# A change to a kernel

A Trainium2 kernel in raw Bass. Each change is traced through the code before it is run; then its result is given, and at the end why.

## The inputs

From the reference program:

~~~python
D_MODEL = 1024
BATCH = 1
SEQ = 256
DEPTH = 1
DEC_BATCH = 8
DEC_SEQ = 4
PAST_LEN = 256
PAGE_SIZE = 128
HEAD_DIM = 64
MIX_WIDTH = D_MODEL
SB_WIDTH = MIX_WIDTH // 2
NSA_WIDTH = MIX_WIDTH - SB_WIDTH
H_SB = SB_WIDTH // HEAD_DIM
H_NSA = NSA_WIDTH // HEAD_DIM
KV_GROUPS = 2
HPG = H_NSA // KV_GROUPS
COMP_BLOCK = 32
COMP_STRIDE = 16
COMP_HID = 128
SEL_BLOCK = 64
TOP_N = 8
WINDOW = 512
Q_BLOCK = 128
PEER_HEADS = 8
N_KEYS = 128
N_EXPERTS = N_KEYS * N_KEYS
PEER_TOPK = 16
D_KEY = 256
TOK_CHUNK = 256
ALPHA = (2.0 * DEPTH) ** 0.25
BETA = (8.0 * DEPTH) ** -0.25
LN_EPS = 1e-5
NEG = -1e30
FORCE = 1e4
SCALE = HEAD_DIM ** -0.5
OFF_SBKV = SB_WIDTH
OFF_QB = 3 * SB_WIDTH
OFF_NSAKV = OFF_QB + NSA_WIDTH
OFF_WIN = OFF_NSAKV + 4 * KV_GROUPS * HEAD_DIM
OFF_GATE = OFF_WIN + 2 * KV_GROUPS * HEAD_DIM
IN_COLS = OFF_GATE + 3 * H_NSA
kernel_name = 'hybrid_stickbreak_nsa_peer_step'
_drawn_inputs = setup_inputs
def setup_inputs(seed: int = 0) -> dict:
    key = jax.random.key(seed)
    ks = jax.random.split(key, 20)
    nrm = lambda k, shape, scale: jax.random.normal(k, shape, jnp.float32) * scale
    n_pages = PAST_LEN // PAGE_SIZE
    n_used = DEC_BATCH * n_pages
    n_pool = n_used + max(1, n_used // 4)
    win_buf = min(WINDOW, PAST_LEN)
    page_table = jax.random.permutation(ks[0], n_pool)[:n_used].reshape(DEC_BATCH, n_pages).astype(jnp.int32)
    return {
        'x_prompt': nrm(ks[1], (BATCH, SEQ, D_MODEL), 1.0),
        'x_sample': nrm(ks[2], (DEC_BATCH, DEC_SEQ, D_MODEL), 1.0),
        'cache_sb_kv': nrm(ks[3], (DEPTH, n_pool, PAGE_SIZE, 2, H_SB, HEAD_DIM), 1.0),
        'cache_nsa_kv': nrm(ks[4], (DEPTH, n_pool, PAGE_SIZE, 4, KV_GROUPS, HEAD_DIM), 1.0),
        'cache_win_kv': nrm(ks[5], (DEPTH, DEC_BATCH, win_buf, 2, KV_GROUPS, HEAD_DIM), 1.0),
        'page_table': page_table,
        'w_in': nrm(ks[6], (DEPTH, D_MODEL, IN_COLS), D_MODEL ** -0.5),
        'cmp_pe': nrm(ks[7], (DEPTH, 2, COMP_BLOCK, HEAD_DIM), 0.1),
        'cmp_w1': nrm(ks[8], (DEPTH, 2, COMP_BLOCK, HEAD_DIM, COMP_HID), (COMP_BLOCK * HEAD_DIM) ** -0.5),
        'cmp_w2': nrm(ks[9], (DEPTH, 2, COMP_HID, HEAD_DIM), COMP_HID ** -0.5),
        'mix_norm_g': 1.0 + nrm(ks[10], (DEPTH, MIX_WIDTH), 0.02),
        'w_out': nrm(ks[11], (DEPTH, MIX_WIDTH, D_MODEL), BETA * MIX_WIDTH ** -0.5),
        'ln1_g': 1.0 + nrm(ks[12], (DEPTH, D_MODEL), 0.02),
        'ln1_b': nrm(ks[13], (DEPTH, D_MODEL), 0.02),
        'peer_w_q': nrm(ks[14], (DEPTH, D_MODEL, PEER_HEADS * D_KEY), D_MODEL ** -0.5),
        'peer_sub_keys': nrm(ks[15], (DEPTH, PEER_HEADS, 2, N_KEYS, D_KEY // 2), (D_KEY // 2) ** -0.5),
        'peer_u': nrm(ks[16], (DEPTH, N_EXPERTS, D_MODEL), D_MODEL ** -0.5),
        'peer_v': nrm(ks[17], (DEPTH, N_EXPERTS, D_MODEL), BETA),
        'ln2_g': 1.0 + nrm(ks[18], (DEPTH, D_MODEL), 0.02),
        'ln2_b': nrm(ks[19], (DEPTH, D_MODEL), 0.02),
    }
def setup_inputs(seed=0):
    import zlib
    import numpy as np
    out = dict(_drawn_inputs(seed))
    spreads = {}
    factors = {}
    for name, (base, spread) in spreads.items():
        noise = np.random.default_rng([zlib.crc32(name.encode()), seed]).standard_normal(out[name].shape)
        drawn = base * np.exp(spread * noise) if base else spread * noise
        out[name] = __import__('jax').numpy.asarray(drawn.astype(out[name].dtype))
    for name, factor in factors.items():
        out[name] = (out[name] * factor).astype(out[name].dtype)
    return out
~~~

## The kernel

This version passes the check below. Parts that the changes do not touch are left out, as marked.

~~~python
from contextlib import ExitStack
import numpy as np
import concourse.bass as bass
from concourse import mybir
F32 = mybir.dt.float32
F32R = mybir.dt.float32r
BF16 = mybir.dt.bfloat16
I32 = mybir.dt.int32
U32 = mybir.dt.uint32
ALU = mybir.AluOpType
ACT = mybir.ActivationFunctionType
AX = mybir.AxisListType.X
D = 1024
KD = D // 128
TP = 256
NB = 8
TS = 4
T = TP + NB * TS
DT = TP
# ... lines 20 to 26 left out
EPS = 1e-5
BIG = 1e30
NC_ = 15
NSEQ = 1 + NB
ZT = 23
KA, VA, QB, CK, SK, SV, WK, WV, GT = 4, 8, 12, 16, 18, 19, 20, 21, 22
NE = 128
TOPK = 16
# ... lines 35 to 41 stand in the diff
    return ((bits + 0x7fff + (bits >> 16 & 1)) >> 16).astype(np.uint16).view(np.float32)
def constants():
    c = {}
    s = np.arange(128)[:, None]
    t = np.arange(128)[None, :]
    c["ident"] = (s == t) * 1.0
    c["negtri"] = (s >= t) * -1.0
    c["negones"] = -np.ones((128, 128))
# ... lines 50 to 95 left out
    order, at, parts = {}, 0, []
    last = ["ident", "ones", "iota", "rowoff", "rowlen", "fold"]
    for name, a in sorted(c.items(), key=lambda x: x[0] not in last):
# ... lines 99 to 102 left out
CONST, CONST_ARRAY = constants()
NCONST = CONST_ARRAY.shape[1]
NLIVE = sum(CONST[n][1] for n in ("ident", "ones", "iota", "rowoff", "rowlen", "fold"))
def trunk(nc, xT, w_in, w_gate, w_out, w_q, keysT, uT, v, u_rows, w1, pe_cmp, w2, vecs, ln2_rows, cache_sb, cache_nsa,
# ... lines 107 to 109 left out
    with ctx:
# ... lines 111 to 113 left out
        def at(name, shape, where, dt=F32):
            return nc.alloc_sbuf_tensor_at(name, [shape[0]] + list(shape[1:]), dt, offset=base + 4 * where)
# ... lines 116 to 123 left out
        at_con = bump(max(NCONST, NLIVE + KD * T))
        con = at("con", [128, NCONST], at_con)
        vec = at("vec", [128, 5, KD], bump(5 * KD))
        pt = at("pt", [1, PAGES], bump(PAGES), I32)
        at_ring = bump(4 * D)
        ring = at("ring", [128, 4, D], at_ring)
        at_x = bump(KD * T)
        at_h = bump(KD * T)
        at_a = bump(NE * T)
        at_w1 = bump(4096)
# ... lines 134 to 140 left out
        vnat = at("vnat", [128, 3, 6, 128], at_h)
# ... lines 142 to 191 left out
        w1s = at("w1s", [128, 2, 16, 128], at_w1)
# ... lines 193 to 198 left out
        zrow = at("zrow", [128, 2, PAST + 32], at_ring + 3072)
        lss = at("lss", [128, 768], at_ring + 1536)
        sc_ = at("sc_", [128, 16, NC_], at_cmp + 4096)
        ptns = at("ptns", [32, 2, 256], at_w1 + 3072)
        ptcs = at("ptcs", [NC_, 256], at_w1 + 3584)
        ssc = at("ssc", [128, 2, NC_], at_w1 + 3840)
        sm = at("sm", [128, 160], at_w1 + 3872)
        pb = at("pb", [128, 4, 2, 384], at_w1)
        ptb = at("ptb", [128, 2, 2, 384], at_a + KD * T + 1024)
        ptss = at("ptss", [128, 2, 512], at_w1)
        os_ = at("os_", [128, 2, 128], at_w1 + 1536)
        h_hi = at("h_hi", [128, KD, T], at_h, F32R)
        h_lo = at("h_lo", [128, KD, T], at_con + NLIVE, F32R)
        E = [at_e + 2 * D * q for q in range(4)]
# ... lines 213 to 218 stand in the diff
        assert at_a + 6144 + 512 <= at_e
        r0 = at_e + 8 * D
        qT = at("qT", [128, 4, T], r0)
        r1 = r0 + 4 * T
        step = at("step", [128, 8 * TOPK, TOPK], r1, BF16)
        prod = at("prod", [128, 8 * TOPK, TOPK], r1 + 1024, BF16)
        dlt = at("dlt", [128, 8, 2, TOPK], r1 + 2048, BF16)
        rowlen = at("rowlen", [128, TOPK], r1 + 2176, BF16)
# ... lines 227 to 238 left out
        gates = at("gates", [128, NE, DT], at_a)
        h4 = at("h4", [128, KD, 4, 32], r3)
        hrow = at("hrow", [128, D], at_a + NE * DT + 3 * D)
        urow = at("urow", [128, 4, D], r3 + 2 * D)
        assert r3 + 6 * D <= at_a + NE * DT
        vrow = at("vrow", [128, 2, D], at_a + NE * DT)
        sacc = at("sacc", [128, D], at_a + NE * DT + 2 * D)
        assert NE * DT + 4 * D <= NE * T
        u_out = at("u_out", [128, 2, DT], at_x)
        slotT = at("slotT", [128, 3, DT], at_x + 2 * DT)
        one_a = at("one_a", [128, 2, 2, 128], at_x + 5 * DT)
        one_b = [at("one_b0", [128, 2, 128], at_x + 5 * DT + 512), at("one_b1", [128, 2, 128], rest)]
        assert at_x + 5 * DT + 768 <= at_x + 8 * T - 128
        y_hi = at("y_hi", [128, 2, DT], at_x, F32R)
        y_lo = at("y_lo", [128, 2, DT], at_x + 2 * T, F32R)
        a_in = at("a_in", [128, 4, DT], at_x + 4 * T)
        assert at_x + 8 * T <= at_h
# ... lines 256 to 259 left out
        ln2 = at("ln2", [128, 2, D], at_a)
        ztok = at("ztok", [128, 2, D], at_h)
        zsam = at("zsam", [32, D], at_a + 2 * D)
        AFTER = 12
        assert 3 * D <= AFTER * DT
        a_dram = nc.dram_tensor("activations", [NE, 128, DT], F32, kind="Internal").ap()
        ps = ctx.enter_context(nc.psum_tensor("ps", [128, 8, 512], F32))
# ... lines 267 to 269 left out
        def sem(name):
            return ctx.enter_context(nc.semaphore(name))
        con_in, small_in, pt_in, cmp_in, nsk_in, win_in, keys_in = map(
            sem, ("con_in", "small_in", "pt_in", "cmp_in", "nsk_in", "win_in", "keys_in"))
        x_in = [sem(f"x_in{q}") for q in range(4)]
        k_in = [sem(f"k_in{q}") for q in range(2)]
        v_in = [sem(f"v_in{q}") for q in range(2)]
        x_h, x_l, o_h, o_l = map(sem, ("x_h", "x_l", "o_h", "o_l"))
        full = [sem(f"ring_full{r}") for r in range(4)]
        gate_mm, z_sb, v_mm, v_sb, q_ready, cmp_ready, zero_done = map(sem, (
            "gate_mm", "z_sb", "v_mm", "v_sb", "q_ready", "cmp_ready", "zero_done"))
        cmp_laid, ch_mm, ch_sb, ckv_mm, ckv_sb = map(sem, ("cmp_laid", "ch_mm", "ch_sb", "ckv_mm", "ckv_sb"))
        sb_qk, sb_z, sb_ln, sb_sp, sb_tri, sb_arg, sb_w, sb_pv, sb_o = map(sem, (
            "sb_qk", "sb_z", "sb_ln", "sb_sp", "sb_tri", "sb_arg", "sb_w", "sb_pv", "sb_o"))
        ss_qk, ss_row, ss_t, ss_new, ss_ln, ss_sp, ss_tri, ss_arg, ss_w, ss_pv, ss_pick, ss_tok, ss_o = map(sem, (
            "ss_qk", "ss_row", "ss_t", "ss_new", "ss_ln", "ss_sp", "ss_tri", "ss_arg", "ss_w", "ss_pv", "ss_pick",
            "ss_tok", "ss_o"))
        nc_qk, nc_s, nc_e, nc_p = map(sem, ("nc_qk", "nc_s", "nc_e", "nc_p"))
        np_free = sem("np_free")
        rm_add, ln_s, ln_q, ln_mu, ln_mu2 = map(sem, ("rm_add", "ln_s", "ln_q", "ln_mu", "ln_mu2"))
        np_qk, np_s, np_e, np_p, np_t, np_pt, np_pv, np_o = map(sem, (
            "np_qk", "np_s", "np_e", "np_p", "np_t", "np_pt", "np_pv", "np_o"))
        ns_qk, ns_b, ns_r, ns_t, ns_s, ns_e, ns_p, ns_tb, ns_pt, ns_pv, ns_o = map(sem, (
            "ns_qk", "ns_b", "ns_r", "ns_t", "ns_s", "ns_e", "ns_p", "ns_tb", "ns_pt", "ns_pv", "ns_o"))
        rm_sq, rm_mm, rm_sd, rm_on = map(sem, ("rm_sq", "rm_mm", "rm_sd", "rm_on"))
        m_pre = sem("m_pre")
        ln_mm, ln_c, ln_sq, ln_v, ln_sd, ln_g, ln_h = map(sem, (
            "ln_mm", "ln_c", "ln_sq", "ln_v", "ln_sd", "ln_g", "ln_h"))
        h_h, h_l, q_sb, s_mm, s_sb = map(sem, ("h_h", "h_l", "q_sb", "s_mm", "s_sb"))
# ... lines 299 to 305 stand in the diff
        d_mm, ln2_in, z_var, z_sd, z_out = map(sem, ("d_mm", "ln2_in", "z_var", "z_sd", "z_out"))
        h4_ready, hr_mm, hr_sb, ix_ready, u_dot, s_act, v_acc, f_mm = map(sem, (
            "h4_ready", "hr_mm", "hr_sb", "ix_ready", "u_dot", "s_act", "v_acc", "f_mm"))
        ug_in = [sem(f"ug_in{r}") for r in range(4)]
        vg_in = [sem(f"vg_in{r}") for r in range(2)]
        dve_link, act_link = map(sem, ("dve_link", "act_link"))
        out_y, out_kv, out_win = map(sem, ("out_y", "out_kv", "out_win"))
        N_IN, N_OUT, N_Q = GT, KD, 16
        AT_OUT, AT_Q = N_IN, N_IN + N_OUT
        AT_U = AT_Q + N_Q
        AT_V = AT_U + NE
        def filled(n):
            return n % 4, 16 * (n // 4 + 1)
        U_ALONE = NE - DT // 8
        def place(n):
            return n % 4 if n < AT_U + U_ALONE else 4 + n % 2
        block = ctx.enter_context(nc.Block())
        @block.sync
        def _(sp):
# ... lines 325 to 341 left out
            def store(r, act_done, dst):
                sp.wait_ge(u_act, act_done)
                sp.dma_start(dst, u_out[:, r % 2, :]).then_inc(spill[r % 2], 16)
            for n in range(8):
                load(AT_U + n, uT[n])
                if n >= 6:
                    store(n, 4 + n - 5, a_dram[n - 6])
            with sp.Fori(2, NE // 4) as i:
                for r in range(4):
                    sp.wait_ge(part_lo[(AT_U + r) % 4], 2 * i + 2 * ((AT_U + r) // 4))
                    sp.dma_start(ring[:, (AT_U + r) % 4, :], tile(uT, i, r)).then_inc(full[(AT_U + r) % 4], 16)
                    store(r, 4 * i + r - 1, tile(a_dram, i - 2 + r // 2, (r + 2) % 4))
            for n in range(NE, NE + 6):
                if n < NE + 4:
                    load(AT_U + n, v[n - NE])
                if n == NE + 5:
                    for r in range(2):
                        sp.wait_ge(spill[r], 16 * 2)
                    sp.wait_ge(g_mm, 2 + DT // 2)
# ... lines 361 to 363 left out
            for r in range(2):
                sp.wait_ge(spill[r], 16 * NE // 2)
            def values_in(first, last):
                with sp.Fori(first, last) as i:
# ... lines 368 to 378 left out
            for tt in range(2):
                for half in range(2):
                    x = slice(half * 512, (half + 1) * 512)
# ... lines 382 to 387 left out
        def _(pool):
# ... lines 389 to 411 left out
            pool.wait_ge(w_mm, 2 * N_IN)
# ... lines 413 to 428 left out
            for n in range(AT_OUT, AT_OUT + 4):
                slot = n % 4
                pool.wait_ge(part_hi, 2 * (n + 1))
                nc.gpsimd.tensor_tensor(w_lo[slot][:, :], ring[:, slot, :], w_hi[slot][:, :].bitcast(F32),
                                        ALU.subtract).then_inc(part_lo[slot], 2)
# ... lines 434 to 442 left out
            def row_in(r, slot, added):
                if added is not None:
                    pool.wait_ge(v_acc, added)
                nc.gpsimd.indirect_dma_start(vrow[:, r % 2, :], None, v_rows, at_slot(slot)).then_inc(vg_in[r % 2], 16)
            row_in(0, 0, None)
            row_in(1, 1, None)
            pool.wait_ge(g_sb, 4 + DT // 4)
# ... lines 450 to 452 left out
        def _(pe):
            mm = nc.tensor.matmul
            ident = k("ident")
            pe.sem_inc(g_mm, 2)
            def parts(slot, hi_, lo_, c, bank, start, stop):
                block_ = slice(c * 128, (c + 1) * 128)
# ... lines 459 to 463 left out
            def project(slot, x, bank, lows, between=lambda kd: None, kds=range(KD), x_low=None, width=T):
                for kd in kds:
                    if x_low is not None:
                        pe.wait_ge(x_low, kd + 1)
                    if kd % 4 == 0:
                        pe.wait_ge(lows[0], lows[1 + kd // 4])
                    ins = parts(slot, x[0][:, kd, 0:width], x[1][:, kd, 0:width], kd, bank, kd == 0, kd == KD - 1)
                    if kd % 4 == 3:
                        ins.then_inc(w_mm, 1)
                    between(kd)
            def halves(i, n):
                return part_lo[n % 4], 2 * i + (2 * (n // 4) + 1), 2 * i + (2 * (n // 4) + 2)
            x_parts, o_parts, h_parts = (x_hi, x_lo), (o_hi, o_lo), (h_hi, h_lo)
# ... lines 477 to 657 left out
            def np_values(u):
# ... lines 659 to 665 left out
                for kt, q0, x in ((0, 0, slice(0, 256)), (1, 128, slice(256, 384))):
# ... lines 667 to 670 left out
            def ss_values(w, part):
                for b in range(4):
                    rows = slice(32 * b, 32 * b + 32)
# ... lines 674 to 738 left out
            for w in range(2):
# ... lines 740 to 742 left out
                for part in range(5):
                    p, br = part // 2, part % 2
                    for b in range(4 * w, 4 * w + 4):
                        out = ps[b % 4 * 32:b % 4 * 32 + 32, 4 + w, 0:128]
                        c = slice(p * 256 + b * 32, p * 256 + (b + 1) * 32)
# ... lines 748 to 758 left out
            def first_tiles(tiles, kds):
                for c in tiles:
                    project(place(AT_OUT + c), o_parts, 4 + c, halves(0, AT_OUT + c), kds=kds, x_low=o_l)
# ... lines 762 to 765 left out
            for c in range(4, KD):
                pe.wait_ge(m_pre, c - 3)
                project(place(AT_OUT + c), o_parts, c, halves(0, AT_OUT + c))
# ... lines 769 to 772 left out
            def scores(slot, key_tile, copied, free):
                pe.wait_ge(q_sb, copied)
                pe.wait_ge(s_sb, free)
                for tt, (t0, n) in enumerate(TOK):
                    p0 = 0 if tt < 2 else 32 * slot
                    ins = mm(ps[p0:p0 + n, 4 + slot, tt * 128:(tt + 1) * 128], qT[:, slot, t0:t0 + n], key_tile,
                             start=True, stop=True)
                ins.then_inc(s_mm, 1)
            for kd in range(KD):
                pe.wait_ge(h_h, kd + 1)
                for c in range(3):
                    if kd % 4 == 0:
                        lows = halves(0, AT_Q + c)
                        pe.wait_ge(lows[0], lows[1 + kd // 4])
                    slot, block_ = (AT_Q + c) % 4, slice(kd * 128, (kd + 1) * 128)
                    mm(ps[:, c, 0:T], w_hi[slot][:, block_], h_hi[:, kd, :], start=kd == 0, stop=False)
                    mm(ps[:, c, 0:T], w_lo[slot][:, block_], h_hi[:, kd, :], start=False, stop=False)
            for kd in range(KD):
                pe.wait_ge(h_l, kd + 1)
                for c in range(3):
                    ins = mm(ps[:, c, 0:T], w_hi[(AT_Q + c) % 4][:, kd * 128:(kd + 1) * 128], h_lo[:, kd, :],
# ... lines 794 to 799 stand in the diff
                pe.wait_ge(q_sb, c + 3)
                if c >= 1:
                    project((AT_Q + c + 2) % 4, h_parts, (c + 2) % 4, halves(0, AT_Q + c + 2))
            for r in range(4):
# ... lines 804 to 811 stand in the diff
                ins = mm(ps[:, 4 + c // 4, c % 4 * 128:(c % 4 + 1) * 128], h4[:, c, :, :], ident, start=True, stop=True)
            ins.then_inc(hr_mm, 1)
# ... lines 814 to 821 stand in the diff
            pe.wait_ge(hr_sb, 1)
            for c in range(3):
                for tt, (t0, n) in enumerate(TOK[0:2]):
                    ins = nc.tensor.transpose(ps[:, 4 + c, t0:t0 + n], pick[0:n, tt, c, :], ident[0:n, 0:n])
                ins.then_inc(rt_t, 1)
            experts_up(U_ALONE // 4 - 1, U_ALONE // 4)
            pe.wait_ge(rt_slot, 3)
            with pe.Fori(0, DT // 32) as i:
                for r in range(4):
                    def pair(kd):
                        if kd % 2 == 0:
                            return
                        q = kd // 2
                        pe.wait_ge(one_ready, 16 * i + (4 * r + q + 1))
                        if q % 2 == 0:
                            pe.wait_ge(g_sb, 8 * i + (2 * r + q // 2 + 1))
# ... lines 838 to 841 left out
                        ins.then_inc(g_mm, 1)
                    pe.wait_ge(u_act, 4 * i + (U_ALONE + r + 1))
                    project(4 + r % 2, h_parts, r, halves(i, AT_U + U_ALONE + r), pair, width=DT)
            pe.wait_ge(id_scaled, 1)
            for bank in range(4):
                tok = slice(bank // 2 * 128, bank // 2 * 128 + 128)
                pe.wait_ge(u_act, 4 + NE - 3 + bank)
                for part in (h_hi, h_lo):
                    for c in range(4):
                        ins = mm(ps[:, bank, c * 128:(c + 1) * 128], part[:, bank % 2 * 4 + c, tok].bitcast(F32),
                                 scaled_id[:, :], start=part is h_hi and c == 0, stop=False, skip_group_check=True)
            ins.then_inc(f_mm, 1)
            pe.wait_ge(g_sb, 4 + DT // 4)
            def experts_down(r, lows, ready, start, stop):
                pe.wait_ge(y_l, ready)
                slot = 4 + r % 2
                def part(tt, half):
                    x, tok = slice(half * 512, (half + 1) * 512), slice(tt * 128, (tt + 1) * 128)
                    hi, lo = y_hi[:, r % 2, tok], y_lo[:, r % 2, tok]
                    out = ps[:, 2 * tt + half, :]
                    mm(out, hi, w_hi[slot][:, x], start=start, stop=False, skip_group_check=True)
                    mm(out, lo, w_hi[slot][:, x], start=False, stop=False, skip_group_check=True)
                    return mm(out, hi, w_lo[slot][:, x], start=False, stop=stop, skip_group_check=True)
                if stop:
                    pe.wait_ge(lows[0], lows[2])
# ... lines 867 to 870 left out
                for half in range(2):
                    pe.wait_ge(lows[0], lows[1 + half])
                    part(0, half)
                    part(1, half).then_inc(w_mm, 1)
            for r in range(4):
                experts_down(r, halves(0, AT_V + r), r + 1, False, False)
            with pe.Fori(1, NE // 4 - 2) as i:
                for r in range(4):
                    experts_down(r, halves(i, AT_V + r), 4 * i + r + 1, False, False)
            pe.wait_ge(v_acc, SLOTS)
            for half in range(2):
                x = slice(half * 512, (half + 1) * 512)
# ... lines 883 to 885 left out
            for r in range(8):
                n = NE - 8 + r
                experts_down(r % 4, halves(0, AT_V + n), n + 1, False, r == 7)
        @block.scalar
        def _(act):
            A = nc.scalar.activation
# ... lines 892 to 896 left out
            def high(ring_slot, arrived, slot, half=None, used=None):
                act.wait_ge(full[ring_slot], arrived)
                if used is not None:
                    act.wait_ge(w_mm, used)
                x = slice(0, D) if half is None else slice(half * D // 2, (half + 1) * D // 2)
                nc.scalar.copy(w_hi[slot][:, x], ring[:, ring_slot, x]).then_inc(part_hi, 2 if half is None else 1)
            def high_of(n, used=None):
                high(*filled(n), place(n), used=used)
            act.sem_inc(z_sb, 4)
            high_of(0)
            for c in range(KD):
                act.wait_ge(x_in[c // 2], 16)
                nc.scalar.copy(x_hi[:, c, :], xTs[:, c, :]).then_inc(x_h, 1)
            for n in range(1, 4):
                high_of(n)
            for c in range(N_IN):
                act.wait_ge(w_mm, 2 * (c + 1))
                scaled = c // 4 in (0, QB // 4)
                A(zT[:, c, :], ps[:, c % 4, 0:T], ACT.Copy, scale=SCALE if scaled else 1.0).then_inc(z_sb, 1)
# ... lines 916 to 918 left out
            nc.scalar.copy(zT[0:24, GT, :], ps[0:24, 2, 0:T]).then_inc(z_sb, 1)
            log_and_exp = "natural_log_exp_and_others"
            nc.scalar.preload_act_table_set(log_and_exp)
            def natural(tt):
# ... lines 923 to 925 left out
                nc.scalar.copy(vnat[0:n, tt, 0:4, :], ps[0:n, a, :].rearrange("p (a b) -> p a b", b=128))
                nc.scalar.copy(vnat[0:n, tt, 4:6, :], ps[0:n, b, 0:256].rearrange("p (a b) -> p a b", b=128))
                if tt == 2:
                    nc.scalar.copy(knat[:, :], ps[0:n, b, 256:384])
                A(gnat[0:n, tt, :], ps[0:n, b, 384:408], ACT.Exp, scale=-1.0).then_inc(v_sb, 1)
            def sb_soft(p):
# ... lines 932 to 935 left out
                link(A(x, zb[:, p % 2, :, :], ACT.Abs))
                link(A(x, x, ACT.Exp, scale=-1.0))
                A(x, x, ACT.Ln, bias=1.0).then_inc(sb_ln, 1)
            def sb_exp(p):
                act.wait_ge(sb_arg, p + 1)
                A(zb[:, p % 2, :, :], zb[:, p % 2, :, :], ACT.Exp).then_inc(sb_w, 1)
            def hidden(j):
                act.wait_ge(ch_mm, j + 1)
                link(nc.scalar.copy(cb[:, j:j + 1], ps[:, 5 + j, 2 * NSEQ * NC_:2 * NSEQ * NC_ + 1]))
                A(hdn[:, j, :], ps[:, 5 + j, 0:2 * NSEQ * NC_], ACT.Gelu_apprx_tanh,
# ... lines 946 to 961 left out
            nc.scalar.copy(zss[:, 0:512], ps[:, 2, :])
            A(lss[:, 0:512], ps[:, 2, :], ACT.Abs)
            act.wait_ge(ckv_mm, 1)
            nc.scalar.copy(ckT[:, :, :], ps[:, 5, 0:NSEQ * NC_].rearrange("p (s n) -> p s n", n=NC_)).then_inc(ckv_sb, 1)
            act.wait_ge(ss_new, 1)
            link(A(lss[0:32, 512:768], zss[0:32, 512:768], ACT.Abs))
            parts = ((slice(0, 128), slice(0, 512)), (slice(0, 32), slice(512, 768)))
            for rows, c in parts:
                ins = A(lss[rows, c], lss[rows, c], ACT.Exp, scale=-1.0)
            link(ins)
            for rows, c in parts:
                ins = A(lss[rows, c], lss[rows, c], ACT.Ln, bias=1.0)
            ins.then_inc(ss_ln, 1)
            act.wait_ge(ckv_mm, 2)
            for m in range(3):
                w, row = ((4, 0), (4, 0), (1, 32))[m]
                ins = nc.scalar.copy(cv[:, 4 * m:4 * m + w, :], ps[row:row + NC_, (7, 6, 6)[m], 0:w * 128].rearrange(
                    "p (s n) -> p s n", n=128))
            ins.then_inc(ckv_sb, 1)
            def np_exp(u):
                act.wait_ge(np_s, u + 1)
                for g in range(2):
                    for tt, c in enumerate((slice(0, 128), slice(128, 384))):
                        y = (u % 2) * 16 + 2 * g + tt
                        ins = A(pb[:, u % 4, g, c], ps[:, 2 * (u % 2) + g, c], ACT.Exp, bias=sm[:, y:y + 1],
                                accum_out=sm[:, y + 4:y + 5])
                ins.then_inc(np_e, 1)
            def np_copy(u):
# ... lines 990 to 992 left out
                nc.scalar.copy(ptb[:, u % 2, :, :], ps[:, 4:6, 0:384])
                nc.scalar.copy(ptc[:, u % 2, :].rearrange("p (a b) -> p a b", b=128),
                               ps[0:NC_, 4:6, 384:512]).then_inc(np_pt, 1)
            def ss_exp():
                act.wait_ge(ss_arg, 1)
                for rows, c in parts:
                    ins = A(zss[rows, c], zss[rows, c], ACT.Exp)
                ins.then_inc(ss_w, 1)
            def ns_exp():
                act.wait_ge(ns_s, 1)
                for w in range(2):
                    for br in range(2):
                        y = 64 + 2 * br + w
                        A(spb[:, br, w, :], spb[:, br, w, :], ACT.Exp, bias=sm[:, y:y + 1], accum_out=sm[:, y + 8:y + 9])
                    y = 64 + 4 + w
                    ins = A(ssc[:, w, :], ssc[:, w, :], ACT.Exp, bias=sm[:, y:y + 1], accum_out=sm[:, y + 8:y + 9])
                ins.then_inc(ns_e, 1)
            act.wait_ge(nc_s, 1)
            A(sc_[:, :, :], sc_[:, :, :], ACT.Exp).then_inc(nc_e, 1)
# ... lines 1012 to 1024 left out
            for c in range(4):
                A(sqb[:, c, :], oT[:, c, :], ACT.Square).then_inc(rm_sq, 1)
            act.wait_ge(ns_tb, 1)
            nc.scalar.copy(ptss[:, :, :], ps[:, 2:4, :])
            nc.scalar.copy(ptns[:, :, :], ps[0:32, 0, :].rearrange("p (a b) -> p a b", b=256))
            nc.scalar.copy(ptcs[:, :], ps[0:NC_, 1, 0:256]).then_inc(ns_pt, 1)
            def deviation(out, sums, n):
                link(A(out, sums, ACT.Ln, scale=1.0 / n, bias=k("eps")))
                return A(out, out, ACT.Exp, scale=-0.5)
            act.wait_ge(rm_mm, 1)
            deviation(srow[:, :], ps[:, 7, 0:T], 512).then_inc(rm_sd, 1)
            for c in range(4):
                act.wait_ge(rm_on, c + 1)
                nc.scalar.copy(o_hi[:, c, :], oT[:, c, :]).then_inc(o_h, 1)
            act.wait_ge(ns_pv, 1)
            nc.scalar.copy(os_[:, :, :], ps[:, 4:6, 0:128]).then_inc(ns_r, 1)
# ... lines 1041 to 1043 left out
            for c in range(4, KD):
                A(sqb[:, c, :], oT[:, c, :], ACT.Square).then_inc(rm_sq, 1)
# ... lines 1046 to 1048 left out
            for c in range(4, KD):
                act.wait_ge(rm_on, c + 1)
                nc.scalar.copy(o_hi[:, c, :], oT[:, c, :]).then_inc(o_h, 1)
            for c in range(KD):
# ... lines 1053 to 1055 left out
                A(sqb[:, c, :], xTs[:, c, :], ACT.Square).then_inc(ln_sq, 1)
            act.wait_ge(ln_mu, 1)
            A(mean2[:, :], mean[:, :], ACT.Square).then_inc(ln_mu2, 1)
# ... lines 1059 to 1062 left out
            for c in range(KD):
                act.wait_ge(ln_g, c + 1)
                A(h_hi[:, c, :], xTs[:, c, :], ACT.Identity, bias=vec[:, 2, c:c + 1]).then_inc(h_h, 1)
            act.sem_inc(q_sb, 4)
            act.sem_inc(s_sb, 4)
            def scores_out(c):
                act.wait_ge(s_mm, c + 1)
                nc.scalar.copy(sT[:, 0:2, c, :], ps[:, 4 + c % 4, 0:256].rearrange("p (t k) -> p t k", k=128))
                rows = slice(c % 4 * 32, c % 4 * 32 + 32)
                nc.scalar.copy(sS[rows, c // 4, :], ps[rows, 4 + c % 4, 256:384]).then_inc(s_sb, 1)
            for m in range(N_Q):
                act.wait_ge(w_mm, 2 * (AT_Q + m + 1))
                if m >= 4:
                    act.wait_ge(s_mm, m - 3)
                nc.scalar.copy(qT[:, m % 4, :], ps[:, m % 4, 0:T]).then_inc(q_sb, 1)
                high_of(AT_Q + m + 4)
                if m >= 2:
                    scores_out(m - 2)
# ... lines 1081 to 1104 stand in the diff
                A(pick[:, tt, 2, :], pick[:, tt, 2, :], ACT.Exp).then_inc(rt_exp, 1)
            for r in range(8):
                if r == 4:
                    for c in range(3):
                        act.wait_ge(rt_t, c + 1)
# ... lines 1110 to 1119 stand in the diff
                    for half in range(2):
                        if half:
                            gelu(i, r, U_ALONE)
                        high(slot, 16 * i + value, 4 + r % 2, half, 8 * i + (2 * (AT_U + U_ALONE + r) + half + 1))
                        act.wait_ge(g_mm, 16 * i + (2 + 4 * r + 2 * half + 2))
                        nc.scalar.copy(gates[:, :, bass.ds(32 * i + (8 * r + 4 * half), 4)],
                                       ps[:, 4 + (2 * r + half) % 4, :].rearrange("p (t j) -> p j t", j=128)
                                       ).then_inc(g_sb, 1)
            def high_y(r, ready, used=None):
                act.wait_ge(y_mul, ready)
                if used is not None:
                    act.wait_ge(w_mm, used)
                nc.scalar.copy(y_hi[:, r % 2, :], a_in[:, r % 4, :]).then_inc(y_h, 1)
            def highs_down(i, j):
                slot, value = filled(AT_V + j)
                used = 8 * i + 2 * (AT_V + j - 2)
                high(slot, 16 * i + value, 4 + j % 2, 0, used + 1)
                high_y(j, 4 * i + j + 1, used + 2)
                high(slot, 16 * i + value, 4 + j % 2, 1, used + 2)
            for j in range(2):
                act.wait_ge(spill[j], 16 * NE // 2)
# ... lines 1141 to 1146 left out
            def root(n, rows):
                act.wait_ge(z_var, n + 1)
                A(spread[rows, n, 1:2], spread[rows, n, 1:2], ACT.Sqrt).then_inc(z_sd, 1)
            for j in range(NE - 8, NE):
                highs_down(0, j)
                if j == NE - 4:
                    root(0, slice(0, 32))
            root(1, slice(0, 128))
            root(2, slice(0, 128))
        @block.vector
        def _(dve):
            V = nc.vector
            done = [0]
            def link(ins):
                done[0] += 1
                ins.then_inc(dve_link, 1)
                dve.wait_ge(dve_link, done[0])
            def low(highs, ring_slot, slot, half=None):
                dve.wait_ge(part_hi, highs)
# ... lines 1166 to 1171 stand in the diff
                if n == AT_U + U_ALONE - 4 and not routed:
# ... lines 1173 to 1178 stand in the diff
                V.tensor_tensor(x_lo[:, c, :], xTs[:, c, :], x_hi[:, c, :].bitcast(F32), ALU.subtract).then_inc(x_l, 1)
            while lows[0] < N_IN:
                low_next()
            dve.wait_ge(z_sb, 4 + ZT)
            for g in range(2):
                for par in range(2):
                    for j in range(2):
                        ins = V.tensor_copy(cmpT[par * HD:(par + 1) * HD, g, j, :, :],
                                            zT[g * HD:(g + 1) * HD, CK + j, par:TP:2].rearrange("p (a m) -> p m a", m=8))
            ins.then_inc(cmp_ready, 1)
            def sb_mask(p):
# ... lines 1190 to 1195 left out
                V.tensor_tensor(out[:, :, 0:3:2, :], z[:, :, 0:3:2, :],
                                k("block").unsqueeze(1).unsqueeze(1).to_broadcast([128, 2, 2, 128]), ALU.add)
                V.tensor_copy(out[:, :, 1, :], z[:, :, 1, :]).then_inc(sb_z, 1)
            def sb_plus(p):
                dve.wait_ge(sb_ln, p + 1)
                V.scalar_tensor_tensor(lb[:, p % 2, :, :], zb[:, p % 2, :, :], 0.0, lb[:, p % 2, :, :],
                                       ALU.max, ALU.add).then_inc(sb_sp, 1)
            def sb_argument(p):
                dve.wait_ge(sb_tri, p + 1)
                b = 1 + 2 * (p % 2)
                V.tensor_tensor(zb[:, p % 2, :, :], zb[:, p % 2, :, :], ps[:, b:b + 2, 0:384], ALU.add).then_inc(sb_arg, 1)
# ... lines 1207 to 1212 left out
            for g in range(2):
                half = slice(g * HD, (g + 1) * HD)
# ... lines 1215 to 1221 left out
            for rows, tt in ((slice(0, 128), slice(0, 2)), (slice(0, 32), slice(2, 3))):
                link(V.tensor_scalar(gnat[rows, tt, :], gnat[rows, tt, :], 1.0, None, ALU.add))
# ... lines 1224 to 1240 left out
            V.tensor_tensor(zss[0:32, 512:768].rearrange("p (w c) -> p w c", w=2), ps[0:32, 3:5, 384:512],
                            k("blockn", 32).rearrange("p (w c) -> p w c", w=2), ALU.add).then_inc(ss_new, 1)
# ... lines 1243 to 1245 left out
            V.tensor_tensor(spb[:, 1, :, :], ps[:, 0:2, 0:PAST + 32], tab, ALU.add).then_inc(np_free, 1)
            V.tensor_tensor(spb[:, 0, :, :], ps[:, 3:5, 0:PAST + 32], tab, ALU.add)
            V.tensor_tensor(ssc[:, :, :], ps[:, 3, 288:320].rearrange("p (w n) -> p w n", n=16)[:, :, 0:NC_],
                            k("sctab").unsqueeze(1).to_broadcast([128, 2, NC_]), ALU.add)
# ... lines 1250 to 1255 left out
            V.tensor_tensor(sc_[:, :, :].rearrange("p (g a) b -> p g a b", g=2),
                            ps[:, 2:6:3, 0:128].rearrange("p g (a b) -> p g a b", b=16)[:, :, :, 0:NC_],
                            k("cbias").rearrange("p (g a b) -> p g a b", g=2, b=NC_), ALU.add).then_inc(np_free, 1)
# ... lines 1259 to 1261 left out
            def ns_maxima():
                V.tensor_reduce(sm[:, 64:68].rearrange("p (b w) -> p b w", w=2), spb[:, :, :, :], AX, ALU.max, negate=True)
                V.tensor_reduce(grow[:, :, :], gtmp[:, :, :].rearrange("p w (h b) -> p w b h", b=3), AX, ALU.add)
                V.tensor_reduce(sm[:, 68:70], ssc[:, :, :], AX, ALU.max, negate=True).then_inc(ns_s, 1)
            def ss_plus():
                dve.wait_ge(ss_ln, 1)
                V.scalar_tensor_tensor(lss[:, 0:512], zss[:, 0:512], 0.0, lss[:, 0:512], ALU.max, ALU.add)
                V.scalar_tensor_tensor(lss[0:32, 512:768], zss[0:32, 512:768], 0.0, lss[0:32, 512:768],
                                       ALU.max, ALU.add).then_inc(ss_sp, 1)
            def nc_scale():
# ... lines 1272 to 1275 left out
                link(V.tensor_reduce(tot, sc_[:, :, :], AX, ALU.add))
# ... lines 1277 to 1282 left out
            def ss_argument():
                dve.wait_ge(ss_tri, 1)
                V.tensor_tensor(zss[:, 0:512], zss[:, 0:512], ps[:, 7, 0:512], ALU.add)
                V.tensor_tensor(zss[0:32, 512:768], zss[0:32, 512:768], ps[0:32, 6, 256:512], ALU.add).then_inc(ss_arg, 1)
# ... lines 1287 to 1297 left out
            def np_scale(u):
# ... lines 1299 to 1304 left out
                for g in range(2):
                    for tt, c in enumerate((slice(0, 128), slice(128, 384))):
# ... lines 1307 to 1384 left out
            def squares_summed(c):
# ... lines 1386 to 1390 left out
                else:
                    V.tensor_tensor(rrow[:, :], rrow[:, :], sqb[:, c, :], ALU.add).then_inc(ln_q, 1)
            for c in range(KD):
                dve.wait_ge(w_mm, 2 * AT_OUT + (4 + c + 1 if c < 4 else 2 * (c + 1)))
                V.scalar_tensor_tensor(xTs[:, c, :], xTs[:, c, :], ALPHA, ps[:, 4 + c % 4, 0:T],
                                       ALU.mult, ALU.add).then_inc(m_pre, 1)
# ... lines 1397 to 1401 left out
                elif c == KD - 1:
                    V.tensor_tensor(srow[:, :], srow[:, :], xTs[:, c, :], ALU.add).then_inc(ln_s, 1)
# ... lines 1404 to 1414 left out
            def h_low(c):
                dve.wait_ge(h_h, c + 1)
                V.scalar_tensor_tensor(h_lo[:, c, :], xTs[:, c, :], vec[:, 2, c:c + 1], h_hi[:, c, :].bitcast(F32),
                                       ALU.add, ALU.subtract).then_inc(h_l, 1)
            dve.wait_ge(ln_mm, 1)
            V.tensor_scalar(mean[:, :], ps[:, 0, 0:T], 1.0 / D, None, ALU.mult).then_inc(ln_mu, 1)
# ... lines 1421 to 1426 left out
            link(V.scalar_tensor_tensor(srow[:, :], ps[:, 1, 0:T], 1.0 / D, mean2[:, :], ALU.mult, ALU.max))
# ... lines 1428 to 1441 left out
            V.tensor_tensor(h4[:, :, :, :], four(h_hi), four(h_lo), ALU.add).then_inc(h4_ready, 1)
            while lows[0] < AT_Q + 4:
                low_next()
            owed = [1.0]
            def pace(work, per_tile=PACE):
# ... lines 1447 to 1469 left out
            for c in range(16):
# ... lines 1471 to 1473 left out
                pace(2, PACE_Q if c < 10 else PACE)
            top16([(sS[:, q, :], val[:, 2, q // 2, q % 2, :], idx[:, 2, q // 2, q % 2, :]) for q in range(4)])
            pace(4)
            def route(tt, H, shifted):
                link(V.tensor_copy(idf[:, 0:H, :, :], idx[:, tt, 0:H, :, :]))
                s1, s2 = val[:, tt, 0:H, 0, :], val[:, tt, 0:H, 1, :]
                for i in range(5):
                    w = ROWLEN[i]
                    V.tensor_tensor(cand[:, 0:H, ROWOFF[i]:ROWOFF[i] + w], s2[:, :, 0:w],
                                    s1[:, :, i:i + 1].to_broadcast([128, H, w]), ALU.add)
                V.tensor_tensor(cand[:, 0:H, ROWOFF[5]:ROWOFF[8]].rearrange("p h (i j) -> p h i j", j=2),
                                s1[:, :, 5:8].unsqueeze(3).to_broadcast([128, H, 3, 2]),
                                s2[:, :, 0:2].unsqueeze(2).to_broadcast([128, H, 3, 2]), ALU.add)
                link(V.tensor_tensor(cand[:, 0:H, ROWOFF[8]:NCAND], s1[:, :, 8:16],
                                     s2[:, :, 0:1].to_broadcast([128, H, 8]), ALU.add))
# ... lines 1489 to 1502 left out
                def pick_from(out, steps):
# ... lines 1504 to 1506 left out
                    link(V.tensor_reduce(out, prod[:, 0:n, :], AX, ALU.add))
# ... lines 1508 to 1517 left out
            link(V.scalar_tensor_tensor(posf[:, 0:SLOTS], pick[:, 2, 1, 0:SLOTS], 128.0, pick[:, 2, 0, 0:SLOTS],
                                        ALU.mult, ALU.add))
# ... lines 1520 to 1523 left out
            for j in range(SLOTS):
                dve.wait_ge(ug_in[j % 4], 16 * (j // 4 + 1))
                V.tensor_tensor_reduce(urow[:, j % 4, :], urow[:, j % 4, :], hrow[:, :], 1.0, 0.0, ALU.mult, ALU.add,
                                       sact[:, j:j + 1]).then_inc(u_dot, 1)
                pace(1)
            while lows[0] < AT_U + U_ALONE - 4:
                low_next()
            routed.append(True)
            def normalise(e, H, ready):
                dve.wait_ge(rt_exp, ready)
                s = ssum[:, ready - 1, 0:H]
                link(V.tensor_reduce(s, e, AX, ALU.add))
                link(V.reciprocal(s, s))
                return V.tensor_tensor(e, e, s.unsqueeze(2).to_broadcast([128, H, TOPK]), ALU.mult)
            link(normalise(sgate[:, :].rearrange("p (h k) -> p h k", k=TOPK), 2, 1))
            for tt in range(2):
                normalise(pick[:, tt, 2, :].rearrange("p (h k) -> p h k", k=TOPK), 8, 2 + tt).then_inc(rt_pick, 1)
            while lows[0] < AT_U + U_ALONE:
                low_next()
# ... lines 1543 to 1551 stand in the diff
            link(V.tensor_tensor(sgate[:, :], sgate[:, :], sact[:, :], ALU.mult))
            with dve.Fori(0, DT // 32) as i:
                for r in range(4):
                    for q in range(4):
                        t0 = 8 * r + 2 * q
                        dve.wait_ge(g_mm, 16 * i + (4 * r + q + 1))
                        for t in range(2):
                            at_t = bass.ds(32 * i + (t0 + t), 1)
                            V.tensor_scalar(one_a[:, q % 2, t, :], k("iota"), slotT[:, 0, at_t], slotT[:, 2, at_t],
                                            ALU.is_equal, ALU.mult)
                        V.tensor_tensor(one_b[q % 2][:, :, :], k("iota").unsqueeze(1).to_broadcast([128, 2, 128]),
                                        slotT[:, 1, bass.ds(32 * i + t0, 2)].unsqueeze(2).to_broadcast([128, 2, 128]),
                                        ALU.is_equal).then_inc(one_ready, 1)
# ... lines 1565 to 1582 left out
            def add_row(q, gate, arrived, added):
                dve.wait_ge(vg_in[q], arrived)
                dve.wait_ge(v_acc, added)
                V.scalar_tensor_tensor(sacc[:, :], vrow[:, q, :], gate, sacc[:, :], ALU.mult, ALU.add).then_inc(v_acc, 1)
            dve.wait_ge(g_sb, 4 + DT // 4)
            for j in range(2):
                weigh(j, slice(j, j + 1), 16)
            low_half(0, AT_V + 1, 1)
            low_y(0, 1)
            weigh(2, slice(2, 3), 16)
# ... lines 1593 to 1609 left out
            def center(n, rows, banks, out, half):
                x = slice(half * 512, (half + 1) * 512)
                V.scalar_tensor_tensor(out[:, x], ps[rows, banks + half, :], spread[rows, n, 0:1], ln2[rows, 0, x],
                                       ALU.subtract, ALU.mult)
            def variance(n, rows):
                link(V.bn_aggr(spread[rows, n, :], stats[rows, n, :, :]))
                V.tensor_scalar(spread[rows, n, 1:2], spread[rows, n, 1:2], EPS, None, ALU.add).then_inc(z_var, 1)
# ... lines 1617 to 1619 left out
            def finish(n, rows, out, half):
                x = slice(half * 512, (half + 1) * 512)
                return V.scalar_tensor_tensor(out[:, x], out[:, x], inv[rows, n:n + 1], ln2[rows, 1, x], ALU.mult, ALU.add)
            samples, every = slice(0, 32), slice(0, 128)
# ... lines 1624 to 1651 left out
def lay_out(x_prompt, x_sample, cache_sb_kv, cache_nsa_kv, cache_win_kv, page_table, w_in, cmp_pe, cmp_w1,
# ... lines 1653 to 1655 left out
    x = np.concatenate([np_(x_prompt).reshape(-1, D), np_(x_sample).reshape(-1, D)])
    feat = lambda a: a.reshape(a.shape[0], KD, 128).transpose(2, 1, 0)
    def tiles(w):
        return w.reshape(KD, 128, -1, 128).transpose(2, 1, 0, 3).reshape(w.shape[1] // 128, 128, D)
# ... lines 1660 to 1723 left out
~~~

## The check

Each version is built for the chip and then run in the instruction-level simulator with its race detector on. The run must end, and the outputs must be finite and agree with the reference within bounds. A version can fail by a data race, a semaphore race, a deadlock, NaN or inf, wrong values, a read of memory that it has not written, or a refusal by the build. The simulator fills memory that was never written with NaN and refuses most reads of bytes that still belong to an earlier tile.

## Change 1, to the kernel above

~~~diff
--- before.py
+++ after.py
@@ -35,7 +35,7 @@
 ROWLEN = [TOPK // (i + 1) for i in range(TOPK)]
 ROWOFF = [sum(ROWLEN[:i]) for i in range(TOPK)]
 NCAND = sum(ROWLEN)
-PACE, PACE_Q = 1.2, 2.0
+PACE, PACE_Q = 1.05, 2.0
 SLOPES = [2.0 ** (-(h + 1)) for h in range(8)]
 def packed(a):
     bits = np.ascontiguousarray(a.astype(np.float32)).view(np.uint32)
@@ -213,6 +213,9 @@
         P = [at_w1 + 2 * D * q for q in range(2)]
         w_hi = [at(f"w_hi{q}", [128, D], where, F32R) for q, where in enumerate(E + P)]
         w_lo = [at(f"w_lo{q}", [128, D], where + D, F32R) for q, where in enumerate(E + P)]
+        h_apart = at_h - (at_con + NLIVE)
+        h_both = at("h_both", [128, 2, h_apart], at_con + NLIVE, F32R)
+        u_sum = at("u_sum", [128, 4, DT], at_w1 + 3 * D)
         keys = at("keys", [128, 16, 128], at_a)
         sT = at("sT", [128, 2, 16, 128], at_a + 2048)
         sS = at("sS", [128, 4, 128], at_a + 6144)
@@ -299,7 +302,7 @@
         part_hi, w_mm = map(sem, ("part_hi", "w_mm"))
         part_lo = [sem(f"part_lo{r}") for r in range(4)]
         rt_exp_in, rt_exp, rt_pick, rt_t, rt_slot = map(sem, ("rt_exp_in", "rt_exp", "rt_pick", "rt_t", "rt_slot"))
-        u_act, one_ready, g_mm, g_sb = map(sem, ("u_act", "one_ready", "g_mm", "g_sb"))
+        u_act, u_low, u_add, one_ready, g_mm, g_sb = map(sem, ("u_act", "u_low", "u_add", "one_ready", "g_mm", "g_sb"))
         spill = [sem(f"spill{r}") for r in range(2)]
         a_full = [sem(f"a_full{r}") for r in range(4)]
         y_mul, y_h, y_l, id_scaled = map(sem, ("y_mul", "y_h", "y_l", "id_scaled"))
@@ -794,6 +797,20 @@
                              start=False, stop=kd == KD - 1)
                     if kd == KD - 1:
                         ins.then_inc(w_mm, 2)
+            def up_tile(slot, bank, lows):
+                both = ps[:, bank, :].rearrange("p (a t) -> p a t", a=2)
+                for kd in range(KD):
+                    if kd % 4 == 0:
+                        pe.wait_ge(lows[0], lows[1 + kd // 4])
+                    block_ = slice(kd * 128, (kd + 1) * 128)
+                    last = kd == KD - 1
+                    if last:
+                        mm(both[:, 1, :], w_lo[slot][:, block_], h_hi[:, kd, 0:DT], start=False, stop=False)
+                    ins = mm(both, w_hi[slot][:, block_], h_both[:, :, kd * T:kd * T + DT], start=kd == 0, stop=last)
+                    if not last:
+                        ins = mm(both[:, 1, :], w_lo[slot][:, block_], h_hi[:, kd, 0:DT], start=False, stop=False)
+                    if kd % 4 == 3:
+                        ins.then_inc(w_mm, 1)
             pe.wait_ge(keys_in, 16)
             for c in range(14):
                 scores(c % 4, keys[:, c, :], 4 + c + 1, c + 1)
@@ -804,8 +821,7 @@
                 if r < 2:
                     scores(2 + r, keys[:, 14 + r, :], 4 + 15 + r, 15 + r)
                 pe.wait_ge(q_sb, 4 + 12 + r + 1)
-                pe.wait_ge(u_act, r + 1)
-                project((AT_U + r) % 4, h_parts, r, halves(0, AT_U + r), width=DT)
+                up_tile((AT_U + r) % 4, r, halves(0, AT_U + r))
             pe.wait_ge(h4_ready, 1)
             pe.wait_ge(s_sb, 4 + 14)
             for c in range(KD):
@@ -814,8 +830,8 @@
             def experts_up(first, last):
                 with pe.Fori(first, last) as i:
                     for r in range(4):
-                        pe.wait_ge(u_act, 4 * i + r + 1)
-                        project((AT_U + r) % 4, h_parts, r, halves(i, AT_U + r), width=DT)
+                        pe.wait_ge(u_add, 4 * i + r + 1)
+                        up_tile((AT_U + r) % 4, r, halves(i, AT_U + r))
             experts_up(1, U_ALONE // 4 - 1)
             pe.wait_ge(rt_pick, 2)
             pe.wait_ge(s_sb, 4 + 16)
@@ -1081,24 +1097,34 @@
             act.sem_inc(u_act, 4)
             act.sem_inc(g_sb, 4)
             def gelu(i, r, first=0):
-                act.wait_ge(w_mm, 8 * i + 2 * (AT_U + first + r + 1))
-                if first + r >= 2:
-                    act.wait_ge(spill[r % 2], 32 * i + 16 * ((first + r) // 2))
-                A(u_out[:, r % 2, :], ps[:, r, 0:DT], ACT.Gelu_apprx_tanh).then_inc(u_act, 1)
-            def gelu_then_high(i, r, first=0):
-                gelu(i, r, first)
-                n = AT_U + first + r + 4
-                slot, value = filled(n)
-                high(slot, 16 * i + value, place(n))
+                t = first + r
+                if first < U_ALONE:
+                    act.wait_ge(u_add, 4 * i + (4 + t + 1))
+                else:
+                    act.wait_ge(w_mm, 8 * i + 2 * (AT_U + t + 1))
+                if t >= 2:
+                    act.wait_ge(spill[t % 2], 32 * i + 16 * (t // 2))
+                x = u_sum[:, t % 4, :] if first < U_ALONE else ps[:, r, 0:DT]
+                A(u_out[:, t % 2, :], x, ACT.Gelu_apprx_tanh).then_inc(u_act, 1)
+            def up_step(i, r, first=0, next_high=True):
+                n = AT_U + first + r
+                if next_high:
+                    slot, value = filled(n + 4)
+                    high(slot, 16 * i + value, place(n + 4), used=8 * i + 2 * (n + 1))
+                else:
+                    act.wait_ge(w_mm, 8 * i + 2 * (n + 1))
+                nc.scalar.copy(u_sum[:, r % 4, :], ps[:, r % 4, 0:DT]).then_inc(u_low, 1)
+                if first + r >= 1:
+                    gelu(i, r - 1, first)
             for r in range(4):
                 if r < 2:
                     scores_out(14 + r)
-                gelu_then_high(0, r)
+                up_step(0, r)
             act.wait_ge(hr_mm, 1)
             nc.scalar.copy(hrow[:, :].rearrange("p (a b) -> p a b", b=512), ps[:, 4:6, :]).then_inc(hr_sb, 1)
             with act.Fori(0, U_ALONE // 4 - 3) as i:
                 for r in range(4):
-                    gelu_then_high(i, r, 4)
+                    up_step(i, r, 4)
             act.wait_ge(rt_exp_in, 3)
             A(sgate[:, :], sgate[:, :], ACT.Exp).then_inc(rt_exp, 1)
             for tt in range(2):
@@ -1110,10 +1136,8 @@
                         nc.scalar.copy(slotT[:, c, :], ps[:, 4 + c, 0:DT]).then_inc(rt_slot, 1)
                     act.wait_ge(u_dot, SLOTS)
                     A(sact[:, :], sact[:, :], ACT.Gelu_apprx_tanh).then_inc(s_act, 1)
-                if r < 6:
-                    gelu_then_high(0, r % 4, U_ALONE - 8 + r // 4 * 4)
-                else:
-                    gelu(0, r - 4, U_ALONE - 4)
+                up_step(0, r, U_ALONE - 8, next_high=r < 6)
+            gelu(0, 3, U_ALONE - 4)
             with act.Fori(0, DT // 32) as i:
                 for r in range(4):
                     slot, value = filled(AT_U + U_ALONE + r + 2)
@@ -1166,6 +1190,10 @@
                 x = slice(0, D) if half is None else slice(half * D // 2, (half + 1) * D // 2)
                 V.tensor_tensor(w_lo[slot][:, x], ring[:, ring_slot, x], w_hi[slot][:, x].bitcast(F32),
                                 ALU.subtract).then_inc(part_lo[ring_slot], 2 if half is None else 1)
+            def halves_added(m):
+                dve.wait_ge(u_low, m + 1)
+                V.tensor_tensor(u_sum[:, m % 4, :], u_sum[:, m % 4, :], ps[:, m % 4, DT:2 * DT], ALU.add).then_inc(u_add, 1)
+            dve.sem_inc(u_add, 4)
             lows, routed = [0], []
             def low_next():
                 n = lows[0]
@@ -1173,6 +1201,8 @@
                     return
                 low(2 * (n + 1), n % 4, place(n))
                 lows[0] = n + 1
+                if n >= AT_U + 4:
+                    halves_added(n - AT_U - 4)
             low_next()
             for c in range(KD):
                 dve.wait_ge(x_h, c + 1)
@@ -1543,9 +1573,15 @@
             def low_half(i, n, half):
                 low(8 * i + (2 * n + half + 1), n % 4, 4 + n % 2, half)
             m0 = AT_U + U_ALONE
+            halves_added(U_ALONE - 4)
             low_half(0, m0, 0)
             low_half(0, m0, 1)
+            halves_added(U_ALONE - 3)
+            dve.wait_ge(u_act, 4 + U_ALONE - 2)
             low_half(0, m0 + 1, 0)
+            halves_added(U_ALONE - 2)
+            halves_added(U_ALONE - 1)
+            dve.wait_ge(u_act, 4 + U_ALONE)
             dve.wait_ge(rt_slot, 3)
             dve.wait_ge(s_act, 1)
             V.tensor_scalar(scaled_id[:, :], k("ident"), ALPHA, None, ALU.mult).then_inc(id_scaled, 1)
~~~

### Trace

1. Hunks in order.
 - `PACE` goes from 1.2 to 1.05.
 - New `h_apart`, `h_both` (F32R, from `at_con + NLIVE`) and `u_sum` (4 × 256 words at `at_w1 + 3 * D`).
 - New semaphores `u_low`, `u_add`.
 - PE gains `up_tile` (one 512-column bank); the first four tiles drop a `u_act` wait; `experts_up` waits on `u_add`.
 - ACT: `gelu` reads `u_sum` for tiles below `U_ALONE`; `up_step` does high, copy, then gelu of the previous tile; the tail adds `gelu(0, 3, U_ALONE - 4)`.
 - DVE: `halves_added`, `sem_inc(u_add, 4)`, a call in `low_next`, four explicit calls and two `u_act` waits.

2. Constants: AT_OUT=22, AT_Q=30, AT_U=46, U_ALONE=128-32=96, T=288, DT=256, KD=8.

3. Does `h_both` name the right bytes? Index 0 starts at `h_lo`. Index 1 starts h_apart words later, exactly at `at_h`, which is `h_hi`. The slice `kd * T:kd * T + DT` ends at most at 7*288+256=2272, inside both 2304-word tensors. The declared end is at_h + h_apart. The regions after at_h include 36864 words at `at_a`, and h_apart is far smaller (the parts shown are 4096+2304+2304 and a little more, plus constants), so the end stays inside. PE passed `h_h` and `h_l` at 8 in the query loops before any `up_tile`, so both halves are written.

4. Is the arithmetic complete? The bank holds `a=0`: w_hi·h_lo, and `a=1`: w_hi·h_hi plus w_lo·h_hi. Their sum has the three products of the split scheme. The kd=0 matmul has start and covers all 512 columns. Later ones have start=False, so they add, as the Trainium skill's PSUM page states for bits set by the first. At kd=7 the w_lo matmul comes first and the stop matmul covers the whole bank. Output is 512 fp32, exactly one bank, and the moving operand is 128×512, the limit. The partial-region matmul inside the group lies within the region that start opened.

5. `w_mm`: increments at kd 3 and 7, two a tile, as in `project`. At kd=7 `ins` is the stop matmul, the last issued. At kd=3 it is the w_lo matmul, also last. The count 2(n+1) holds.

6. Can PE overwrite a bank still being read? Tile t waits `u_add >= t+1`. With 4 seeded, t=4 needs 5: tile 0 added. The DVE add follows `u_low`, which follows the ACT copy, so both reads are over. For t=0..3 the dropped wait was r+1 ≤ 4, met by the seed, and the query copies are covered by `q_sb`. After the alone tiles, `project` waits `u_act >= 97` for bank 0: gelu of tile 92, itself behind its add. ACT and DVE read one bank in sequence, never together.

7. `u_sum` reuse: the copy of tile t replaces t-4. ACT's gelu(t-2), issued just before, waited `spill[t%2]` at 16*((t-2)//2), i.e. the store of t-4, which waited that tile's `u_act`. For t=8: gelu(6) needs 16*3, tiles 0, 2, 4 stored. So gelu(4) has finished reading. For t=4..5 the index t-4 is 0 or 1: gelu(2) waits 16 on spill[0], tile 0; gelu(3) waits 16 on spill[1], tile 1. Ordered throughout.

8. Who else owns `at_w1 + 3072..4095`? `w_lo[5]` starts at at_w1+2*1024+1024, the same bytes. First writer is `low_half(0, m0 + 1, 0)`, m0=142, slot 4+143%2=5. Half 0 is words 0-511, u_sum slots 0 and 1: tiles 92, 93. The wait `u_act >= 4 + 94` covers gelu(93). Half 1 covers slots 2 and 3 and comes after `u_act >= 100`, gelu(95). Slot 4 occupies at_w1..+2047 and `w_hi[5]` +2048..3071, disjoint. The attention scratch there (`ptns`, `ptcs`, `ssc`, `sm`) is consumed before the output projection, and the first copy follows `w_mm` of the first expert tile.

9. Indices of gelu with r=-1: first=4, i=0 gives t=3, `u_add >= 8` (seed 4 plus tiles 0..3), slot 3, spill[1] >= 16. At i=20, r=3 the tile is 87, gelu 86. The tail r=0, first=88 gives gelu(87); r=7 gives gelu(94), then `gelu(0,3,92)` gives 95. Every tile once. Later gelus take the old path; 96%2=0 keeps the parity.

10. Add count: `low_next` runs n=50..141, m=0..91; the explicit calls do 92..95. Total 96.

11. Can DVE, ACT and SP block in a ring? `low(n)` with m=n-50 needs high in step m, before the copy raising `u_low`. Gelu(m) comes only in step m+1 and needs add m, which DVE does without later ACT work. SP's load of tile s+4 follows the store of s-3 (`u_act` of gelu(s-3), step s-2), done before ACT's high in step s. Closed for a middle step.

12. Does the faster pace run into the scores? The `pace` body is left out. A low needing step 1 (n=51) needs ACT past `scores_out(15)`, which depends only on PE `scores` and `up_tile(0)`. That needs the low of tile 46, already earlier in DVE order. Step 0 issues no gelu, and gelu(0) in step 1 needs add 0, which DVE reaches in order. A low running ahead therefore waits only on DVE work already behind it.

13. Routing join: before `routed`, lows stop at n=137, m=87; high(137) is in step 87, the Fori's last. PE reaches tile 91 with add 87 done, then waits `rt_pick`. ACT's exponentials precede step 88. Step 92 waits `rt_t`, raised before PE's tiles 92..95. No cycle.

14. Tail: `halves_added(92)` needs step 92's copy. `u_act >= 98` needs gelu(93) in step 94, which needs tile 94 on PE (add 90, low 94, both done) and add 93, issued just before. The wait for 100 needs gelu(95): adds 94 and 95 precede it, and the spill of 93 follows load 99, which needs the low of 95, done. It closes.

15. Semaphores: `u_add` is raised only by DVE, `u_low` only by ACT, both monotone. Two more names are added to the listed declarations.

16. Weighing: the riskiest access is `w_lo[5]` over `u_sum`, closed by `dve.wait_ge(u_act, 4 + U_ALONE - 2)` and the wait for `4 + U_ALONE`. The residual doubt is the group check on the partial-bank matmul and hidden placements. The forecast is a pass.

Verdict before the run: it passes the check (chance of passing: 80 in 100).

### Result

The version read memory that it had not written, or went out of bounds.

~~~text
RuntimeError: Attempt to read data for sbuf tensor h_both_120 (id: 77) accessed memory that's potentially conflicting with
  - h_hi_106 (line 115, 
~~~

## Trying a fix

The message names `h_both` (suffix 120, id 77) as the tensor being read and `h_hi` (suffix 106, allocated at line 115, the `at` helper) as the conflict; it is cut after that. ACT fills `h_hi` and DVE fills `h_lo` through those separate tensors. The first `up_tile` then reads the same bytes through the third allocation, `h_both`, which nothing writes. `h_apart` makes the addresses right, but the simulator still counts the bytes as those of the earlier tensors. The added `h_both` and its read in `up_tile` set this off. The repair must give writers and readers one allocation. Making `h_hi` and `h_lo` views of `h_both` does so for every use and keeps the joint 512-column matmul. `u_sum` is both written and read under its own name, and `w_lo[5]` is rewritten before it is read, so neither repeats the slip.

~~~diff
--- before.py
+++ after.py
@@ -208,12 +208,12 @@
         ptss = at("ptss", [128, 2, 512], at_w1)
         os_ = at("os_", [128, 2, 128], at_w1 + 1536)
-        h_hi = at("h_hi", [128, KD, T], at_h, F32R)
-        h_lo = at("h_lo", [128, KD, T], at_con + NLIVE, F32R)
+        h_apart = at_h - (at_con + NLIVE)
+        h_both = at("h_both", [128, 2, h_apart], at_con + NLIVE, F32R)
+        h_hi = h_both[:, 1, 0:KD * T].rearrange("p (k t) -> p k t", t=T)
+        h_lo = h_both[:, 0, 0:KD * T].rearrange("p (k t) -> p k t", t=T)
         E = [at_e + 2 * D * q for q in range(4)]
         P = [at_w1 + 2 * D * q for q in range(2)]
         w_hi = [at(f"w_hi{q}", [128, D], where, F32R) for q, where in enumerate(E + P)]
         w_lo = [at(f"w_lo{q}", [128, D], where + D, F32R) for q, where in enumerate(E + P)]
-        h_apart = at_h - (at_con + NLIVE)
-        h_both = at("h_both", [128, 2, h_apart], at_con + NLIVE, F32R)
         u_sum = at("u_sum", [128, 4, DT], at_w1 + 3 * D)
         keys = at("keys", [128, 16, 128], at_a)
~~~

Every write of the two halves now goes through `h_both`, so its joint read meets its own bytes at unchanged addresses. No space or count is added. The views are indexed and bitcast as the tensors were. Risks are a left-out use that needs a tensor handle, a check that takes the gap between the halves as accessed, and a later fault in the bank or `u_sum` handshakes. The trace of those handshakes makes a pass likely. Chance of passing: 77 in 100.

The patched version passed the check.

The run confirms that one allocation for writers and readers passes the check; the patched version was not run on a chip. The patch moves no byte and adds no wait: the engines do the same accesses, so it only quiets the ownership check. It gives up nothing of the change. That the views serve "every use" also rests on left-out lines, such as the body of `four`. The printed lines show no other place to mend.

## Why change 1 failed

The rule that decides the case stands in the check's description: the simulator refuses most reads of bytes that still belong to an earlier tile, and the matmul's read of `h_both` was refused as one of them. A matching address does not hand the bytes over. Before the change, `project` and the query loops read each half under the name that ACT or DVE had written, so the rule was met.

Only the checker objects on this point: the Trainium skill's SBUF page describes an operand as a start address with step and count pairs, with no name, and PE has waited for both halves in the query loops before any `up_tile`.

The trace in hindsight. Step 3 went wrong. It asked "Does `h_both` name the right bytes?", checked the address and the `h_h` and `h_l` waits, and concluded "so both halves are written". The step assumed that equal addresses were enough and never asked under which tensor the writes were made.

The printed code shows it: `at` returns `nc.alloc_sbuf_tensor_at(name, ...)`, a new tensor at each call, and the three names come from three such calls over shared bytes.

Step 16 placed the main risk in `w_lo[5]` over `u_sum`. The patched version keeps that overlap and passed, and the waits named there do order it.

To carry over. When a change adds a second allocation over live bytes to read them in another shape, check that the bytes were written through that same tensor; correct addresses and waits do not satisfy this simulator's ownership check, while views of one allocation passed here.
